# A change to a kernel

A Trainium2 kernel in raw Bass. Each change is traced through the code before it is run; then its result is given, and at the end why.

## The inputs

From the reference program:

~~~python
D_MODEL = 1024
BATCH = 1
SEQ = 1024
DEPTH = 1
EPS = 1e-6
MEM_LEN = 256
SSM_WIDTH = D_MODEL // 2
SSM_GROUP = 16
SSM_GROUPS = SSM_WIDTH // SSM_GROUP
SSM_STATE = 64
SGU_WIDTH = D_MODEL // 2
SGU_HEADS = 4
SGU_HEAD_DIM = SGU_WIDTH // SGU_HEADS
CHUNK = 128
XA_HEADS = 4
XA_HEAD_DIM = 128
XA_WIDTH = XA_HEADS * XA_HEAD_DIM
N_BRANCHES = 3
BRANCH_WIDTH = 512
IN_COLS = SSM_WIDTH + 2 * SGU_WIDTH + XA_WIDTH
N_GROUPS = 8
EXPERTS_PER_GROUP = 8
N_EXPERTS = N_GROUPS * EXPERTS_PER_GROUP
TOP_K = 2
D_FF_EXPERT = D_MODEL // 2
MOE_BLOCK = 128
kernel_name = "hybrid_s5_gmlp_memxattn_hmoe"
~~~

The reference program's inputs, by name, type and shape:

~~~text
x: float32 [1, 1024, 1024]
mem: float32 [1, 256, 1024]
g_mix: float32 [1, 1024]
g_mem: float32 [1, 1024]
w_in: float32 [1, 1024, 2048]
w_gate: float32 [1, 1024, 3072]
b_gate: float32 [1, 3072]
lam_re: float32 [1, 32, 64]
lam_im: float32 [1, 32, 64]
log_dt: float32 [1, 32]
b_re: float32 [1, 32, 64, 16]
b_im: float32 [1, 32, 64, 16]
c_re: float32 [1, 32, 16, 64]
c_im: float32 [1, 32, 16, 64]
d_skip: float32 [1, 512]
w_glu: float32 [1, 512, 1024]
b_glu: float32 [1, 1024]
g_sgu: float32 [1, 512]
w_spatial: float32 [1, 4, 128, 128]
b_spatial: float32 [1, 4, 128]
w_kv: float32 [1, 1024, 1024]
w_branch: float32 [1, 3, 512, 1024]
w_out: float32 [1, 1024, 1024]
g_ffn: float32 [1, 1024]
w_group: float32 [1, 1024, 8]
b_group: float32 [1, 8]
w_router: float32 [1, 1024, 64]
b_router: float32 [1, 64]
w1: float32 [1, 64, 1024, 512]
w3: float32 [1, 64, 1024, 512]
w2: float32 [1, 64, 512, 1024]
g_final: float32 [1024]
~~~

## The kernel

This version passes the check below. Parts that the changes do not touch are left out, as marked.

~~~python
from contextlib import ExitStack
import math
import concourse.bass as bass
from concourse import mybir
F32 = mybir.dt.float32
I32 = mybir.dt.int32
U32 = mybir.dt.uint32
ALU = mybir.AluOpType
ACT = mybir.ActivationFunctionType
AX = mybir.AxisListType
P = 128
D = 1024
KD = D // P
T = 1024
NT = T // P
HALF = 512
MEM = 256
NM = MEM // P
W = 512
KW = W // P
HEADS = 4
G = 32
GH = 16
NP_ = 64
PAIRS = G // 2
STEP = 8
CH = T // STEP
QUADS = 4
QP = PAIRS // QUADS
NG, PER = 8, 8
E = NG * PER
# ... lines 32 to 40 left out
FIRST = 1000
ROUTES = E + NG
EPS = 1e-6
N_SSM, N_BIAS = 12, 6
UP_INC = 16 * 2
ANG, SIN, COS = 14, 30, 32
# ... lines 47 to 52 left out
    shape = list(x.shape)
    shape[axis] = n
# ... lines 55 to 68 left out
def program(nc, x, mem, g_mix, g_mem, w_in, w_gate, b_gate, lam_re, lam_im, log_dt, b_re, b_im,
# ... lines 70 to 72 left out
    with ctx:
        def sb(name, shape, dt=F32):
# ... lines 75 to 78 left out
        dve_bank = [ctx.enter_context(nc.psum_tensor(f"dve_bank{i}", [P, 512], F32)) for i in range(4)]
        norm_store = sb("norm_store", [P, KD * T])
        mid_store = sb("mid_store", [P, 8192])
# ... lines 82 to 86 left out
        rows_in = [rows_store[:, D * s:D * (s + 1)] for s in range(2)]
        rows_norm = [rows_store[:, D * s:D * (s + 1)] for s in (2, 3)]
        gain_a = sb("gain_a", [P, D])
# ... lines 90 to 100 left out
        meansq = sb("meansq", [P, NT + NM])
        root = sb("root", [P, NT + NM])
        var = sb("var", [P, NT + NM])
        rstd = sb("rstd", [P, NT + NM])
        consts = sb("consts", [P, 2])
# ... lines 106 to 113 left out
        gather_idx = sb("gather_idx", [CAP, 1], I32)
# ... lines 115 to 121 stand in the diff
        XC_turned = mid_store[:, 0:4096].rearrange("c (z q g s h) -> c z q s g h", z=2, q=QUADS, g=QP, s=STEP)
        YC = unit[5][:, :].rearrange("c (s z q g h) -> c z q s g h", s=STEP, z=2, q=QUADS, g=QP)
# ... lines 124 to 130 left out
        lam_v = unit[9][:, 2304:2304 + 60 * PAIRS].rearrange("p (n j) -> p n j", n=60)
# ... lines 132 to 134 left out
        c_raw = unit[9][:, 3552:3552 + 512].rearrange("q (n p) -> q n p", n=4)
# ... lines 136 to 148 left out
        ysT = unit[10][:, :].rearrange("p (k t) -> p k t", k=KW)
        ysT_phase = unit[10][:, :].rearrange("p (k c s) -> p k s c", k=KW, s=STEP)
# ... lines 151 to 157 stand in the diff
        kT = mid_store[:, 2048:3072].rearrange("p (h m) -> p h m", h=HEADS)
        vm = mid_store[:, 3072:4096].rearrange("p (m c) -> p m c", m=NM)
        v_rows = mid_store[:, 4096:8192].rearrange("p (i c) -> p i c", i=NT)
        qT, uT = tiles(7, KW), tiles(9, KW)
# ... lines 162 to 167 left out
        gates = [b[:, HALF * n:HALF * (n + 1)] for b in rows_norm for n in range(2)]
# ... lines 169 to 171 left out
        xfT = [unit[9][:, 1024 * s:1024 * (s + 1)].rearrange("p (k t) -> p k t", k=KD) for s in range(2)]
        w_route = unit[9][:, 2048:2048 + KD * ROUTES].rearrange("p (k r) -> p k r", k=KD)
        hot = unit[9][:, 2624:2624 + 2 * NT * E].rearrange("p (i c e) -> p i c e", i=NT, c=2)
        lower = unit[9][:, 3648:3776]
        ones = unit[9][:, 3776:3904]
# ... lines 177 to 185 left out
        now = spatialT[:, :, :].rearrange("p h t -> p (h t)")
        lg = now[:, 0:ROUTES]
        masked, trial = now[:, 72:136], now[:, 136:200]
        pick_now = now[:, 200:328].rearrange("p (c e) -> p c e", c=2)
# ... lines 190 to 196 stand in the diff
        w13 = [b[:, :].rearrange("p (w k n) -> p w k n", w=2, k=KD) for b in (norm_store, pair[5], mid_store, pair[8])]
# ... lines 198 to 215 left out
        act_filled, act_drained = sem("act_filled"), sem("act_drained")
        dve_filled, dve_drained = sem("dve_filled"), sem("dve_drained")
        act_step, dve_step, pool_step = sem("act_step"), sem("dve_step"), sem("pool_step")
        consts_made, masks_made = sem("consts_made"), sem("masks_made")
        x_loaded = [sem(f"x_loaded{s}") for s in range(2)]
        x_root, x_row_loaded = sem("x_root"), [sem(f"x_row{i}_loaded") for i in range(NT)]
        root_made = [sem(f"root_made{s}") for s in range(2)]
        row_normed = [sem(f"row_normed{s}") for s in range(2)]
        row_turned = [sem(f"row_turned{s}") for s in range(2)]
        gains_loaded, ssm_loaded, bias_loaded = sem("gains_loaded"), sem("ssm_loaded"), sem("bias_loaded")
        lam_loaded, dt_loaded = sem("lam_loaded"), sem("dt_loaded")
        gain_loaded = {n: sem(f"gain_{n}_loaded") for n in ("mem", "ffn", "final", "spatial")}
# ... lines 228 to 232 left out
        w_loaded = {n: sem(f"w_{n}_loaded") for n in
                    ("ssm", "glu", "k", "vm", "q", "v", "u", "out_lo", "out_hi", "route")}
# ... lines 235 to 237 left out
        sin_args, sin_made, tables_made, toep_made = (
            sem("sin_args"), sem("sin_made"), sem("tables_made"), sem("toep_made"))
        toep_cleared, results_cleared = sem("toep_cleared"), sem("results_cleared")
        skip_made, state_made, y_gelued = sem("skip_made"), sem("state_made"), sem("y_gelued")
# ... lines 242 to 245 left out
        table_cleared, routed, table_filled = sem("table_cleared"), sem("routed"), sem("table_filled")
# ... lines 247 to 261 left out
        act_jobs, dve_jobs = {}, {}
# ... lines 263 to 272 stand in the diff
                        ("branches", 6 * KD), ("out", 4 * NT))),
# ... lines 274 to 276 left out
        def job(jobs, name, i=0):
# ... lines 278 to 292 stand in the diff
            return job(dve_jobs, "attend", 6)
        def mixing_job(i):
            return job(dve_jobs, "attend", 16 + 4 * i if i < 4 else 25 + i)
# ... lines 296 to 304 stand in the diff
                for s in range(SLOTS):
# ... lines 306 to 315 left out
        block = ctx.enter_context(nc.Block())
# ... lines 317 to 326 stand in the diff
                                  ).then_inc(lam_loaded, 16)
# ... lines 328 to 334 stand in the diff
                                  ).then_inc(ssm_loaded, 16)
            for n, v in enumerate((c_re, c_im)):
                for z in range(2):
                    for g2 in range(2):
# ... lines 339 to 344 stand in the diff
            sp.dma_start(glu_bias[:, :], b_glu[0].rearrange("(m p) -> p m", p=P),
                          allow_slow_non_contiguous=True).then_inc(bias_loaded, 16)
            sp.dma_start(sgu_gain[:, :], g_sgu[0].rearrange("(m p) -> p m", p=P),
# ... lines 348 to 355 stand in the diff
                n = (STEP - s) * GH
                sp.dma_start(toep[s * GH:(s + 1) * GH, :, s * GH:P], KT[:, :, 0:n]).then_inc(toep_made, 16)
            sp.wait_ge(act_filled, jobs_end(act_jobs, "bin"))
            sp.dma_start(w_q, columns(w_in[0], 3 * W, W)).then_inc(w_loaded["q"], 16)
            sp.wait_ge(state_made, QUADS)
            mem_tiles = mem[0].rearrange("(i p) d -> i p d", p=P)
            for i in range(NM):
                sp.dma_start(rows_in[i][:, :], mem_tiles[i]).then_inc(x_loaded[i], 16)
            sp.wait_ge(dve_filled, jobs_end(dve_jobs, "o3"))
            sp.dma_start(w_glu_s, w_glu[0].rearrange("(k p) n -> p k n", p=P)).then_inc(w_loaded["glu"], 16)
# ... lines 366 to 372 stand in the diff
            sp.dma_start(w_u, columns(w_in[0], W, W)).then_inc(w_loaded["u"], 16)
# ... lines 374 to 378 left out
            def branch_weights(m, s):
                for i in range(3):
# ... lines 381 to 387 stand in the diff
                branch_weights(lambda a: a[s], s)
            sp.wait_ge(act_filled, u_job(NT - 1) + 1)
            w_out_rows = w_out[0].rearrange("(z k p) n -> z p k n", z=2, p=P)
            sp.dma_start(w_out_s[0], w_out_rows[0]).then_inc(w_loaded["out_lo"], 16)
# ... lines 392 to 468 left out
        def _(pool):
# ... lines 470 to 523 left out
            pool.wait_ge(skip_made, 2 * QUADS)
            pool.dma_start(lane_row[:, :], bc(b_spatial[0].rearrange("h t -> (h t)"), 0, P)
                           ).then_inc(gain_loaded["spatial"], 16)
            pool.wait_ge(dve_filled, jobs_end(dve_jobs, "o3"))
# ... lines 528 to 534 stand in the diff
                                    base=0, pattern=[[0, HEADS], [1, P]], channel_multiplier=-1
                                    ).then_inc(spatial_masked, 1)
            with pool.Fori(0, KD // 2) as t:
                for s in range(2):
                    pool.wait_ge(act_drained, t * 12 + (job(act_jobs, "gates", 6 * s + 6) - 12))
# ... lines 540 to 601 left out
        def _(pe):
            def act_bank_for(n):
                if n >= 4:
                    pe.wait_ge(act_drained, n - 3)
                return act_bank[n % 4]
            def dve_bank_for(n):
                if n >= 4:
                    pe.wait_ge(dve_drained, n - 3)
                return dve_bank[n % 4]
            def accumulate(out_, pairs, first=True):
                for n, (stationary, moving) in enumerate(pairs):
                    ins = nc.tensor.matmul(out_, stationary, moving, start=first and n == 0,
                                           stop=n == len(pairs) - 1)
                return ins
            def turn(bank, blocks, rows=P):
                for n, block_ in enumerate(blocks):
# ... lines 618 to 643 stand in the diff
                    bank = dve_bank_for(job(dve_jobs, "kernel", 2 * q + g2))
                    lanes = slice(64 * g2, 64 * g2 + 64)
                    for j in range(QP):
                        for r in range(2):
# ... lines 648 to 660 stand in the diff
                turn(bank, [Lmat[r][:, 2 * n + j].rearrange("p t h -> p (t h)") for j in range(2) for r in range(2)]
                     ).then_inc(act_filled, 1)
            pe.wait_ge(act_drained, jobs_end(act_jobs, "ssm_proj"))
            def chunk_in(q):
                for n in range(2):
                    bank = act_bank_for(job(act_jobs, f"in{q}", n))
                    turn(bank, [XC[:, PAIRS * n + QP * q + j] for j in range(QP)]).then_inc(act_filled, 1)
# ... lines 668 to 676 left out
            def chunk_out(q):
# ... lines 678 to 684 left out
                for g2 in range(2):
                    lanes = slice(64 * g2, 64 * g2 + 64)
                    for j in range(QP):
                        for r in range(2):
                            ins = nc.tensor.matmul(banks[g2][:, j * P:(j + 1) * P], state[r][lanes, j],
# ... lines 690 to 720 stand in the diff
            def glu(n):
# ... lines 722 to 724 left out
                accumulate(bank[:, :], [(w_glu_s[:, k, W + m * P:W + (m + 1) * P], moving[k]) for k in range(KW)]
                           ).then_inc(act_filled, 1)
# ... lines 727 to 739 left out
            pe.wait_ge(act_drained, jobs_end(act_jobs, "mem"))
            pe.wait_ge(dve_drained, jobs_end(dve_jobs, "mem"))
            pe.wait_ge(w_loaded["k"], 16)
            for h in range(HEADS):
                bank = act_bank_for(job(act_jobs, "k", h))
# ... lines 745 to 755 stand in the diff
                    for h in range(2):
                        ins = nc.tensor.matmul(bank[:, h * MEM:(h + 1) * MEM], qT[:, 2 * n + h, i * P:(i + 1) * P],
                                               kT[:, 2 * n + h], start=True, stop=True)
                    ins.then_inc(act_filled, 1)
            def mixing(i):
                bank = dve_bank_for(mixing_job(i))
                for h in range(HEADS):
# ... lines 763 to 769 stand in the diff
                for n in range(2):
                    bank = dve_bank_for(attend_job(i, n))
# ... lines 772 to 777 left out
                ins = accumulate(bank[:, :], [(w_u[:, k, m * P:(m + 1) * P], nT[:, k, z * HALF:(z + 1) * HALF])
                                              for k in range(KD)])
# ... lines 780 to 785 stand in the diff
                                               probsT[i % 2][:, 2 * h + m], start=m == 0, stop=m == 1)
                ins.then_inc(dve_filled, 1)
                if i == 1:
                    pe.wait_ge(spatial_loaded, 16)
                    bank = dve_bank_for(wT_job())
                    turn(bank, [spatial_raw[:, h] for h in range(HEADS)]).then_inc(dve_filled, 1)
# ... lines 792 to 798 left out
            with pe.Fori(0, KD // 2) as t:
                for s in range(2):
                    pe.wait_ge(gate_loaded[s], (t + 1) * 96)
                    for z in range(2):
                        cols = slice(z * HALF, (z + 1) * HALF)
                        for i in range(3):
# ... lines 805 to 810 left out
                            pe.wait_ge(dve_drained, t * 12 + (b - 3))
                            if n == 1:
                                pe.wait_ge(branch_b, NT)
                            ins = accumulate(dve_bank[b % 4][:, :], [(w_br_s[s][:, i, k], yT[i][:, k, cols]) for k in range(KW)])
                            ins.then_inc(dve_filled, 1)
# ... lines 816 to 822 stand in the diff
                    ins = accumulate(bank[:, :], [(mergedT[:, k, i * P:(i + 1) * P],
                                                   w_out_s[k // 4][:, k % 4, z * HALF:(z + 1) * HALF]) for k in range(KD)])
                    ins.then_inc(dve_filled, 1)
            def rank(i):
                pe.wait_ge(hot_made, 2 * i + 2)
                pe.wait_ge(masks_made, 4)
# ... lines 829 to 855 stand in the diff
            pe.sem_inc(tok_turned, 1)
            def turn_tokens(u):
                pe.wait_ge(tok_gathered, (u + 1) * 16)
                pe.nop(nofuse=True)
                turn(dve_bank[0], [xg[:, k * P:(k + 1) * P] for k in range(KD)], CAP).then_inc(tok_turned, 1)
# ... lines 861 to 883 left out
        def _(act):
# ... lines 885 to 889 left out
            def mean_root(src, dump, s, width=D):
                step(nc.scalar.activation(dump, src, ACT.Square, scale=width ** -0.5,
                                          accum_out=meansq[:, s:s + 1]))
                nc.scalar.activation(root[:, s:s + 1], meansq[:, s:s + 1], ACT.Sqrt, bias=consts[:, 0:1]
                                     ).then_inc(root_made[s], 1)
            def drain(name, i, dst, func=ACT.Copy, width=512, shape=None, bias=None):
                drain_job(job(act_jobs, name, i), dst, func, width, shape, bias)
            def drain_job(n, dst, func=ACT.Copy, width=512, shape=None, bias=None):
                act.wait_ge(act_filled, n + 1)
                src = act_bank[n % 4][:, 0:width]
                if shape:
                    src = src.rearrange(shape[0], **shape[1])
# ... lines 902 to 925 stand in the diff
            def chunk_in(q):
                if q == 0:
                    act.wait_ge(toep_made, 16 * STEP)
                if q >= 2:
# ... lines 930 to 965 stand in the diff
                m = n // 2
                if n == 6:
                    for i in range(NM):
                        drain("mem", i, memT[:, 0:4, i * P:(i + 1) * P], shape=("p (k m) -> p k m", dict(k=4)))
                if n >= 2:
                    act.wait_ge(dve_drained, glu_job(dve_jobs, "glu_a", n - 2) + 1)
                drain_job(glu_job(act_jobs, "glu_b", n), glu_gate[n % 2], ACT.Sigmoid,
# ... lines 973 to 980 stand in the diff
                    act.wait_ge(dve_filled, attend_job(i - 2, 1) + 1)
                act.wait_ge(max_made, i + 1)
                for h in range(HEADS):
                    n = score_job(i) + h // 2
                    ins = nc.scalar.activation(probs[b][:, h], act_bank[n % 4][:, (h % 2) * MEM:(h % 2 + 1) * MEM],
                                               ACT.Exp, bias=soft[:, b, 0, h:h + 1], scale=QK_SCALE,
                                               accum_out=soft[:, b, 1, h:h + 1])
# ... lines 988 to 993 stand in the diff
                z, m = i // KW, i % KW
                drain_job(u_job(i), uT[:, m, z * HALF:(z + 1) * HALF], ACT.Gelu_apprx_tanh)
            with act.Fori(0, KD // 2) as t:
                for n in range(12):
# ... lines 998 to 1003 left out
                    drained(nc.scalar.activation(gates[n % 4], act_bank[g % 4][:, :], ACT.Sigmoid,
                                                 bias=gate_bias_now[:, s, i:i + 1]))
# ... lines 1006 to 1058 left out
        def _(dve):
            v = nc.vector
            step = Steps(dve, dve_step)
            def inverse_root(a, b):
                at = slice(a, b)
                step(v.tensor_scalar(var[:, at], meansq[:, at], EPS, None, ALU.add))
                step(v.reciprocal(rstd[:, at], root[:, at]))
                step(v.tensor_tensor(var[:, at], var[:, at], rstd[:, at], ALU.mult))
                step(v.tensor_tensor(var[:, at], var[:, at], rstd[:, at], ALU.mult))
                step(v.tensor_scalar(var[:, at], var[:, at], -0.5, 1.5, ALU.mult, ALU.add))
                step(v.tensor_tensor(rstd[:, at], rstd[:, at], var[:, at], ALU.mult))
            def norm(dst, src, s, gain):
                return v.scalar_tensor_tensor(out=dst, in0=src, scalar=rstd[:, s:s + 1], in1=gain,
                                              op0=ALU.mult, op1=ALU.mult)
            dve.wait_ge(gains_loaded, 16)
            def drain(name, i, emit):
# ... lines 1075 to 1088 stand in the diff
                step(v.tensor_tensor(o, a, b, op))
            def ts(o, a, s1, op0, s2=None, op1=None):
                step(v.tensor_scalar(o, a, s1, s2, op0, op1) if op1 is not None else v.tensor_scalar(o, a, s1, None, op0))
# ... lines 1092 to 1251 left out
                drain("ysT", s // 2, lambda bank: v.tensor_copy(ysT_phase[:, :, s],
                                                                bank[:, :].rearrange("p (k c) -> p k c", k=KW)))
# ... lines 1254 to 1262 left out
                        drain("mem", i, lambda bank: v.tensor_copy(memT[:, 4:8, i * P:(i + 1) * P],
                                                                   bank[:, :].rearrange("p (k m) -> p k m", k=4)))
# ... lines 1265 to 1288 left out
            def drain_job(n, emit):
                dve.wait_ge(dve_filled, n + 1)
                emit(dve_bank[n % 4]).then_inc(dve_drained, 1)
# ... lines 1292 to 1344 left out
            def residual(i):
                s = i % 2
                dve.wait_ge(x_loaded[s], 16 * (2 + i // 2))
                for z in range(2):
                    n = out_job(i) + z
                    dve.wait_ge(dve_filled, n + 1)
                    cols = slice(z * HALF, (z + 1) * HALF)
                    v.tensor_tensor(rows_in[s][:, cols], dve_bank[n % 4][:, :], rows_in[s][:, cols], ALU.add
                                    ).then_inc(dve_drained, 1)
            def place(i):
                n = rank_job(i)
                dve.wait_ge(dve_filled, n + 1)
                rank = dve_bank[n % 4][:, 0:E]
                ins = v.tensor_tensor(pick_now, hot[:, i], bc(rank, 1, 2), ALU.mult)
                if i == NT - 1:
                    step(ins)
                else:
                    ins.then_inc(dve_drained, 1)
                    dve.wait_ge(dve_drained, n + 1)
                step(v.tensor_reduce(pos[:, i], pick_now, AX.X, ALU.add))
# ... lines 1365 to 1375 stand in the diff
                step(v.tensor_reduce(gtop, lg[:, 0:NG], AX.X, ALU.max))
# ... lines 1377 to 1381 left out
                for c in range(2):
# ... lines 1383 to 1385 left out
                    v.tensor_scalar(hot[:, i, c], rev, mark[:, c:c + 1], None, ALU.is_equal).then_inc(hot_made, 1)
                    dve.wait_ge(hot_made, 2 * i + c + 1)
                    if c == 0:
# ... lines 1389 to 1414 stand in the diff
                            ).then_inc(dve_drained, 1)
            dve.wait_ge(dve_drained, n + 1)
# ... lines 1417 to 1489 left out
~~~

## The check

Each version is built for the chip and then run in the instruction-level simulator with its race detector on. The run must end, and the outputs must be finite and agree with the reference within bounds. A version can fail by a data race, a semaphore race, a deadlock, NaN or inf, wrong values, a read of memory that it has not written, or a refusal by the build. The simulator fills memory that was never written with NaN and refuses most reads of bytes that still belong to an earlier tile.

## Change 1, to the kernel above

~~~diff
--- before.py
+++ after.py
@@ -115,7 +115,7 @@
         nT = norm_store[:, :].rearrange("p (k t) -> p k t", k=KD)
         nT_phase = norm_store[:, :].rearrange("p (k c s) -> p k s c", k=KD, s=STEP)
         h_late = norm_store[:, :].rearrange("p (i d) -> p i d", i=NT)
-        x_rows = mid_store[:, :].rearrange("p (i d) -> p i d", i=NT)
+        x_rows = [mid_store[:, D * ((i + 4) % NT):D * ((i + 4) % NT + 1)] for i in range(NT)]
         XC = mid_store[:, 0:4096].rearrange("c (g n) -> c g n", g=G)
         XC_phase = mid_store[:, 0:4096].rearrange("c (g s h) -> c s g h", g=G, s=STEP)
         XC_quad = mid_store[:, 0:4096].rearrange("c (z q n) -> c z q n", z=2, q=QUADS)
@@ -151,7 +151,7 @@
         def tiles(n, k):
             return unit[n][:, :].rearrange("p (k n) -> p k n", k=k)
         yT = [tiles(6, KW), tiles(9, KW), tiles(10, KW)]
-        w_ssm, w_glu_s = tiles(7, KD), tiles(4, KW)
+        w_ssm, w_glu_s = tiles(5, KD), tiles(4, KW)
         w_k, w_vm, w_q = tiles(5, KD), tiles(8, KD), tiles(8, KD)
         w_v, w_u = tiles(7, KD), tiles(4, KD)
         memT = mid_store[:, 0:2048].rearrange("p (k m) -> p k m", k=KD)
@@ -190,7 +190,7 @@
         gtop, gmark = now[:, 328:329], now[:, 329:330]
         penalty = now[:, 330:338]
         top, mark = now[:, 338:340], now[:, 340:342]
-        block_at, row_at = now[:, 342:344], now[:, 344:346]
+        block_at, row_base = now[:, 342:344], [now[:, 344 + 2 * n:346 + 2 * n] for n in range(2)]
         spatial_raw = mid_store[:, 0:512].rearrange("t (h s) -> t h s", h=HEADS)
         square_x = [b[:, :] for b in rows_norm]
         square_dump = now
@@ -263,10 +263,11 @@
         def plan(jobs, name, n):
             jobs[name] = sum(c for _, c in jobs.values()), n
         for family, rows in (
-            (act_jobs, (("x", NT), ("ssm_proj", STEP), ("v0", 1), ("bin", 8), ("in0", 2), ("in1", 2), ("v1", 4),
-                        ("in2", 2), ("in3", 2), ("v5", 1), ("ysT", STEP // 2), ("v6", 2), ("q", 2 * KW),
-                        ("glu_b", 6), ("mem", NM), ("glu_b6", 2), ("k", HEADS), ("vm", NM),
-                        ("scores", 2 * NT + 2 * KW), ("gates", 6 * KD), ("xfT", 2 * NT))),
+            (act_jobs, (("x0", 2), ("v0", 1), ("x2", 2), ("v1", 1), ("x4", 4), ("v2", 6), ("ssm_proj", STEP),
+                        ("bin", 8), ("in0", 2), ("in1", 2), ("q0", 2), ("in2", 2), ("in3", 2), ("q2", 1), ("q3", 1),
+                        ("q4", 1), ("ysT", STEP // 2), ("q5", 3),
+                        ("glu_b", 6), ("mem", NM), ("glu_b6", 2), ("k", HEADS), ("vm0", 1), ("s0", 2), ("vm1", 1),
+                        ("scores", 2 * NT - 2 + 2 * KW), ("gates", 6 * KD), ("xfT", 2 * NT))),
             (dve_jobs, (("x", NT), ("lam", 1), ("c", 1), ("kernel", 8), ("r0", 2), ("r1", 2), ("o0", 2), ("r2", 2),
                         ("o1", 2), ("r3", 2), ("o2", 2), ("o3", 2), ("ysT", STEP // 2),
                         ("glu_a", 6), ("mem", NM), ("glu_a6", 2), ("attend", 3 * NT + 1 + NT),
@@ -278,15 +279,18 @@
             return jobs[name][0] + i
         def jobs_end(jobs, name):
             return jobs[name][0] + jobs[name][1]
+        def x_job(i):
+            return job(act_jobs, f"x{0 if i < 2 else 2 if i < 4 else 4}", i - (0 if i < 2 else 2 if i < 4 else 4))
         def v_job(i):
-            return job(act_jobs, "v0") if i == 0 else job(act_jobs, f"v{1 if i < 5 else 5 if i < 6 else 6}",
-                                                          i - (1 if i < 5 else 5 if i < 6 else 6))
+            return job(act_jobs, f"v{i}") if i < 2 else job(act_jobs, "v2", i - 2)
+        def q_job(n):
+            return job(act_jobs, "q0", n) if n < 2 else job(act_jobs, f"q{n}") if n < 5 else job(act_jobs, "q5", n - 5)
         def glu_job(jobs, name, n):
             return job(jobs, name, n) if n < 6 else job(jobs, name + "6", n - 6)
         def score_job(i):
-            return job(act_jobs, "scores", 3 * i - 1 if i else 0)
+            return job(act_jobs, "scores", 3 * i - 3) if i else job(act_jobs, "s0")
         def u_job(i):
-            return job(act_jobs, "scores", 3 * i + 4 if i < NT - 1 else 3 * i + 2)
+            return job(act_jobs, "scores", 3 * i + 2 if i < NT - 1 else 3 * i)
         def attend_job(i, n=0):
             return job(dve_jobs, "attend", 3 * i + (i >= 2) + max(0, i - 4) + n)
         def wT_job():
@@ -296,9 +300,9 @@
         def out_job(i):
             return job(dve_jobs, "out", 2 * i if i < 2 else 4 * i - 3)
         def logits_job(i):
-            return job(dve_jobs, "out", 4 * i + 4 if i < NT - 1 else 4 * i + 2)
+            return job(dve_jobs, "out", 4 * i + 4 if i < NT - 1 else 4 * i + 1)
         def rank_job(i):
-            return job(dve_jobs, "out", 4 * i + 7 if i < NT - 2 else 29 + 2 * (i - NT + 2))
+            return job(dve_jobs, "out", 4 * i + 7 if i < NT - 2 else 4 * NT - 2 + (i - NT + 2))
         last_of = range(E - SLOTS, E)
         def each_unit(eng, body, enter=None):
             with eng.Fori(0, TURNS) as t:
@@ -317,10 +321,12 @@
         @block.sync
         def _(sp):
             x_tiles = x[0].rearrange("(i p) d -> i p d", p=P)
-            for i in range(NT):
-                sp.dma_start(x_rows[:, i], x_tiles[i]).then_inc(x_row_loaded[i], 16)
             def columns(w, a, n):
                 return w[:, a:a + n].rearrange("(k p) n -> p k n", p=P)
+            for i in range(NT):
+                if i == 4:
+                    sp.dma_start(w_v, columns(w_in[0], 2 * W, W)).then_inc(w_loaded["v"], 16)
+                sp.dma_start(x_rows[i], x_tiles[i]).then_inc(x_row_loaded[i], 16)
             for n, v in enumerate((lam_re, lam_im)):
                 for g2 in range(2):
                     sp.dma_start(lam_raw[:, n, 64 * g2:64 * g2 + 64], v[0].rearrange("(g j) p -> g j p", g=2)[g2]
@@ -328,7 +334,6 @@
             for g2 in range(2):
                 sp.dma_start(lam_v[64 * g2:64 * g2 + 64, 2], bc(log_dt[0].rearrange("(g j) -> g j", g=2)[g2], 0, 64),
                               allow_slow_non_contiguous=True).then_inc(dt_loaded, 16)
-            sp.dma_start(w_ssm, columns(w_in[0], 0, W)).then_inc(w_loaded["ssm"], 16)
             for n, v in enumerate((b_re, b_im)):
                 for g2 in range(2):
                     sp.dma_start(B_in[n][64 * g2:64 * g2 + 64], v[0].rearrange("(g j) p h -> g p j h", g=2)[g2]
@@ -339,6 +344,7 @@
                         sp.dma_start(c_raw[:, 2 * n + z, 64 * g2:64 * g2 + 64],
                                       v[0].rearrange("(g z j) h p -> z g (j h) p", z=2, g=2)[z, g2]
                                       ).then_inc(ssm_loaded, 16)
+            sp.dma_start(w_ssm, columns(w_in[0], 0, W)).then_inc(w_loaded["ssm"], 16)
             sp.dma_start(lane_row[:, :], bc(d_skip[0], 0, P)).then_inc(bias_loaded, 16)
             sp.dma_start(gate_bias[:, :, :], b_gate[0].rearrange("(i m p) -> p i m", i=3, p=P),
                           allow_slow_non_contiguous=True).then_inc(bias_loaded, 16)
@@ -348,8 +354,6 @@
                           allow_slow_non_contiguous=True).then_inc(bias_loaded, 16)
             sp.dma_start(route_bias[:, 0:NG], bc(b_group[0], 0, P)).then_inc(bias_loaded, 16)
             sp.dma_start(route_bias[:, NG:], bc(b_router[0], 0, P)).then_inc(bias_loaded, 16)
-            sp.wait_ge(act_filled, jobs_end(act_jobs, "ssm_proj"))
-            sp.dma_start(w_v, columns(w_in[0], 2 * W, W)).then_inc(w_loaded["v"], 16)
             sp.wait_ge(dve_drained, jobs_end(dve_jobs, "kernel"))
             sp.wait_ge(results_cleared, 16 * 4)
             for s in range(STEP):
@@ -366,7 +370,7 @@
             sp.wait_ge(act_filled, jobs_end(act_jobs, "ysT"))
             sp.wait_ge(dve_filled, jobs_end(dve_jobs, "ysT"))
             sp.dma_start(w_k, columns(w_kv[0], 0, W)).then_inc(w_loaded["k"], 16)
-            sp.wait_ge(act_filled, jobs_end(act_jobs, "q"))
+            sp.wait_ge(act_filled, jobs_end(act_jobs, "q5"))
             sp.dma_start(w_vm, columns(w_kv[0], W, W)).then_inc(w_loaded["vm"], 16)
             sp.wait_ge(act_filled, jobs_end(act_jobs, "glu_b6"))
             sp.wait_ge(dve_filled, jobs_end(dve_jobs, "glu_a6"))
@@ -381,7 +385,7 @@
                     sp.dma_start(w_br_s[s][:, i], m(branch_cols)[i]).then_inc(gate_loaded[s], 16)
             sp.wait_ge(act_filled, jobs_end(act_jobs, "k"))
             gate_weights(lambda a: a[1], 1)
-            sp.wait_ge(act_filled, jobs_end(act_jobs, "vm"))
+            sp.wait_ge(act_filled, jobs_end(act_jobs, "vm1"))
             gate_weights(lambda a: a[0], 0)
             sp.wait_ge(act_filled, score_job(NT - 1) + 2)
             for s in range(2):
@@ -528,7 +532,7 @@
             pool.dma_start(gain_b[:, :], bc(g_mem[0], 0, P)).then_inc(gain_loaded["mem"], 16)
             pool.wait_ge(dve_drained, jobs_end(dve_jobs, "glu_a6"))
             pool.dma_start(gain_a[:, :], bc(g_ffn[0], 0, P)).then_inc(gain_loaded["ffn"], 16)
-            pool.wait_ge(act_filled, jobs_end(act_jobs, "vm"))
+            pool.wait_ge(act_filled, jobs_end(act_jobs, "vm1"))
             pool.dma_start(spatial_raw, w_spatial[0].rearrange("h t s -> t h s")).then_inc(spatial_loaded, 16)
             pool.wait_ge(dve_drained, wT_job() + 1)
             nc.gpsimd.affine_select(out=spatialT[:, :, :], in_=spatialT[:, :, :], compare_op=ALU.is_ge, fill=0.0,
@@ -618,26 +622,41 @@
                     ins = nc.tensor.transpose(bank[:, n * rows:(n + 1) * rows], block_, ident[0:rows, 0:rows])
                 return ins
             pe.wait_ge(consts_made, 3)
-            for i in range(NT):
-                pe.wait_ge(row_normed[i % 2], i // 2 + 1)
-                bank = act_bank_for(job(act_jobs, "x", i))
-                turn(bank, [x_rows[:, i, k * P:(k + 1) * P] for k in range(4)]).then_inc(act_filled, 1)
-                bank = dve_bank_for(job(dve_jobs, "x", i))
-                turn(bank, [x_rows[:, i, k * P:(k + 1) * P] for k in range(4, 8)]).then_inc(dve_filled, 1)
-            pe.wait_ge(act_drained, NT)
-            pe.wait_ge(dve_drained, NT)
+            def x_turn(a, b):
+                for i in range(a, b):
+                    pe.wait_ge(row_normed[i % 2], i // 2 + 1)
+                    bank = act_bank_for(x_job(i))
+                    turn(bank, [x_rows[i][:, k * P:(k + 1) * P] for k in range(4)]).then_inc(act_filled, 1)
+                    bank = dve_bank_for(job(dve_jobs, "x", i))
+                    turn(bank, [x_rows[i][:, k * P:(k + 1) * P] for k in range(4, 8)]).then_inc(dve_filled, 1)
+            def v_tiles(a, b):
+                for i in range(a, b):
+                    pe.wait_ge(act_drained, x_job(i) + 1)
+                    pe.wait_ge(dve_drained, job(dve_jobs, "x", i) + 1)
+                    bank = act_bank_for(v_job(i))
+                    ins = accumulate(bank[:, :], [(nT[:, k, i * P:(i + 1) * P], w_v[:, k]) for k in range(KD)])
+                    ins.then_inc(act_filled, 1)
+            def ssm_proj(a, b):
+                for s in range(a, b):
+                    bank = act_bank_for(job(act_jobs, "ssm_proj", s))
+                    ins = accumulate(bank[:, :], [(nT_phase[:, k, s], w_ssm[:, k]) for k in range(KD)])
+                    ins.then_inc(act_filled, 1)
+            x_turn(0, 2)
+            pe.wait_ge(w_loaded["v"], 16)
+            v_tiles(0, 1)
+            x_turn(2, 4)
+            v_tiles(1, 2)
+            x_turn(4, NT)
             pe.wait_ge(lam_loaded, 16 * 4)
             bank = dve_bank_for(job(dve_jobs, "lam"))
             turn(bank, [lam_raw[:, n] for n in range(2)], PAIRS).then_inc(dve_filled, 1)
+            v_tiles(2, 5)
+            pe.wait_ge(ssm_loaded, 16 * N_SSM)
+            bank = dve_bank_for(job(dve_jobs, "c"))
+            turn(bank, [c_raw[:, n] for n in range(4)]).then_inc(dve_filled, 1)
+            v_tiles(5, NT)
             pe.wait_ge(w_loaded["ssm"], 16)
-            for s in range(STEP):
-                if s == 2:
-                    pe.wait_ge(ssm_loaded, 16 * N_SSM)
-                    bank = dve_bank_for(job(dve_jobs, "c"))
-                    turn(bank, [c_raw[:, n] for n in range(4)]).then_inc(dve_filled, 1)
-                bank = act_bank_for(job(act_jobs, "ssm_proj", s))
-                ins = accumulate(bank[:, :], [(nT_phase[:, k, s], w_ssm[:, k]) for k in range(KD)])
-                ins.then_inc(act_filled, 1)
+            ssm_proj(0, 3)
             pe.wait_ge(tables_made, 1)
             for q in range(QUADS):
                 for g2 in range(2):
@@ -648,13 +667,7 @@
                             ins = nc.tensor.matmul(bank[0:GH, j * P:(j + 1) * P], B_bar[r][lanes, q * QP + j],
                                                    CO[r][lanes, q * QP + j, 0:STEP], start=r == 0, stop=r == 1)
                     ins.then_inc(dve_filled, 1)
-            pe.wait_ge(w_loaded["v"], 16)
-            def v_tiles(a, b):
-                for i in range(a, b):
-                    bank = act_bank_for(v_job(i))
-                    ins = accumulate(bank[:, :], [(nT[:, k, i * P:(i + 1) * P], w_v[:, k]) for k in range(KD)])
-                    ins.then_inc(act_filled, 1)
-            v_tiles(0, 1)
+            ssm_proj(3, STEP)
             pe.wait_ge(states_in_made, 1)
             for n in range(8):
                 bank = act_bank_for(job(act_jobs, "bin", n))
@@ -690,31 +703,34 @@
                                                    CO[r][lanes, q * QP + j, 1:STEP + 1], start=False,
                                                    stop=r == 1, skip_group_check=True)
                     ins.then_inc(dve_filled, 1)
+            def q_part(a, b):
+                for n in range(a, b):
+                    h, z = n // 2, n % 2
+                    bank = act_bank_for(q_job(n))
+                    ins = accumulate(bank[:, :], [(w_q[:, k, h * P:(h + 1) * P], nT[:, k, z * HALF:(z + 1) * HALF])
+                                                  for k in range(KD)])
+                    ins.then_inc(act_filled, 1)
             chunk_in(0)
             chunk_in(1)
-            v_tiles(1, 5)
+            pe.wait_ge(w_loaded["q"], 16)
+            q_part(0, 2)
             pe.wait_ge(toep_made, 16 * STEP)
             chunk_out(0)
             chunk_in(2)
             chunk_out(1)
             chunk_in(3)
+            q_part(2, 3)
             chunk_out(2)
+            q_part(3, 4)
             chunk_out(3)
-            v_tiles(5, 6)
+            q_part(4, 5)
             pe.wait_ge(y_gelued, 2 * QUADS)
             for s in range(STEP):
                 jobs, bank_for, filled = (act_jobs, act_bank_for, act_filled) if s % 2 == 0 else (
                     dve_jobs, dve_bank_for, dve_filled)
                 bank = bank_for(job(jobs, "ysT", s // 2))
                 turn(bank, [YC_phase[:, s, k * P:(k + 1) * P] for k in range(KW)]).then_inc(filled, 1)
-            v_tiles(6, NT)
-            pe.wait_ge(w_loaded["q"], 16)
-            for h in range(HEADS):
-                for z in range(2):
-                    bank = act_bank_for(job(act_jobs, "q", 2 * h + z))
-                    ins = accumulate(bank[:, :], [(w_q[:, k, h * P:(h + 1) * P], nT[:, k, z * HALF:(z + 1) * HALF])
-                                                  for k in range(KD)])
-                    ins.then_inc(act_filled, 1)
+            q_part(5, 8)
             pe.wait_ge(act_drained, jobs_end(act_jobs, "ysT"))
             pe.wait_ge(dve_drained, jobs_end(dve_jobs, "ysT"))
             pe.wait_ge(w_loaded["glu"], 16)
@@ -745,11 +761,10 @@
                 ins = accumulate(bank[:, 0:MEM], [(w_k[:, k, h * P:(h + 1) * P], memT[:, k]) for k in range(KD)])
                 ins.then_inc(act_filled, 1)
             pe.wait_ge(w_loaded["vm"], 16)
-            for i in range(NM):
-                bank = act_bank_for(job(act_jobs, "vm", i))
+            def vm_part(i):
+                bank = act_bank_for(job(act_jobs, f"vm{i}"))
                 ins = accumulate(bank[:, :], [(memT[:, k, i * P:(i + 1) * P], w_vm[:, k]) for k in range(KD)])
                 ins.then_inc(act_filled, 1)
-            pe.wait_ge(act_drained, jobs_end(act_jobs, "vm"))
             def scores(i):
                 for n in range(2):
                     bank = act_bank_for(score_job(i) + n)
@@ -763,7 +778,10 @@
                     ins = nc.tensor.matmul(bank[:, h * P:(h + 1) * P], v_rows[:, i, h * P:(h + 1) * P],
                                            spatialT[:, h], start=True, stop=True)
                 ins.then_inc(dve_filled, 1)
+            vm_part(0)
+            pe.wait_ge(act_drained, jobs_end(act_jobs, "k"))
             scores(0)
+            vm_part(1)
             pe.wait_ge(w_loaded["u"], 16)
             for i in range(NT):
                 pe.wait_ge(probs_made, i + 1)
@@ -780,6 +798,8 @@
                 ins.then_inc(act_filled, 1)
                 bank = dve_bank_for(attend_job(i, 2))
                 pe.wait_ge(dve_drained, attend_job(i, 2))
+                if i == 0:
+                    pe.wait_ge(act_drained, jobs_end(act_jobs, "vm1"))
                 for h in range(HEADS):
                     for m in range(NM):
                         ins = nc.tensor.matmul(bank[:, h * P:(h + 1) * P], vm[:, m, h * P:(h + 1) * P],
@@ -816,7 +836,6 @@
             pe.wait_ge(merged, 2 * KD)
             pe.wait_ge(w_loaded["out_lo"], 16)
             pe.wait_ge(w_loaded["out_hi"], 16)
-            pe.wait_ge(w_loaded["route"], 32)
             def project(i):
                 for z in range(2):
                     bank = dve_bank_for(out_job(i) + z)
@@ -829,27 +848,34 @@
                 bank = dve_bank_for(rank_job(i))
                 for c in range(2):
                     nc.tensor.matmul(bank[:, 0:E], lower, hot[:, i, c], start=c == 0, stop=False)
+                if i == NT - 1:
+                    for c in range(2):
+                        nc.tensor.matmul(bank[:, 0:E], ones, hot[:, i - 1, c], start=False, stop=False)
                 ins = nc.tensor.matmul(bank[:, 0:E], ones, chosen, start=False, stop=True)
                 if i == NT - 1:
                     for c in range(2):
                         nc.tensor.matmul(bank[:, E:2 * E], ones, hot[:, i, c], start=c == 0, stop=False)
+                        nc.tensor.matmul(bank[:, E:2 * E], ones, hot[:, i - 1, c], start=False, stop=False)
                     ins = nc.tensor.matmul(bank[:, E:2 * E], ones, chosen, start=False, stop=True)
                 ins.then_inc(dve_filled, 1)
             project(0)
             for i in range(NT):
                 if i + 1 < NT:
                     project(i + 1)
-                if i:
-                    rank(i - 1)
                 pe.wait_ge(xf_made, i + 1)
                 for n in range(2):
                     bank = act_bank_for(job(act_jobs, "xfT", 2 * i + n))
                     ins = turn(bank, [rows_norm[i % 2][:, k * P:(k + 1) * P] for k in range(4 * n, 4 * n + 4)])
                     ins.then_inc(act_filled, 1)
+                if i and i < NT - 1:
+                    rank(i - 1)
+                if i == 0:
+                    pe.wait_ge(w_loaded["route"], 32)
                 pe.wait_ge(act_drained, job(act_jobs, "xfT", 2 * i + 2))
                 bank = dve_bank_for(logits_job(i))
                 ins = accumulate(bank[:, 0:ROUTES], [(xfT[i % 2][:, k], w_route[:, k]) for k in range(KD)])
                 ins.then_inc(dve_filled, 1)
+            rank(NT - 2)
             rank(NT - 1)
             pe.wait_ge(dve_drained, jobs_end(dve_jobs, "out"))
             pe.wait_ge(routed, 1)
@@ -902,24 +928,16 @@
                 kw = {"bias": bias} if bias is not None else {}
                 ins = nc.scalar.activation(dst, src, func, **kw)
                 drained(ins)
-            for q in range(2):
-                tiles_ = range(4 * q, 4 * q + 4)
-                for i in tiles_:
+            def squares(q):
+                for i in range(4 * q, 4 * q + 4):
                     act.wait_ge(x_row_loaded[i], 16)
-                    step(nc.scalar.activation(square_x[i % 2], x_rows[:, i], ACT.Square, scale=D ** -0.5,
+                    step(nc.scalar.activation(square_x[i % 2], x_rows[i], ACT.Square, scale=D ** -0.5,
                                               accum_out=meansq[:, i:i + 1]))
                 at = slice(4 * q, 4 * q + 4)
                 nc.scalar.activation(root[:, at], meansq[:, at], ACT.Sqrt, bias=consts[:, 0:1]).then_inc(x_root, 1)
-            for i in range(NT):
-                drain("x", i, nT[:, 0:4, i * P:(i + 1) * P], shape=("p (k t) -> p k t", dict(k=4)))
-            for s in range(STEP):
-                drain("ssm_proj", s, XC_phase[:, s], shape=("c (g h) -> c g h", dict(g=G)))
-                if s == 0:
-                    act.wait_ge(sin_args, 1)
-                    nc.scalar.activation(lam_v[:, SIN:SIN + 2], lam_v[:, ANG:ANG + 2], ACT.Sin, scale=0.5
-                                         ).then_inc(sin_made, 1)
-                    nc.scalar.activation(lam_v[:, COS:COS + 2], lam_v[:, ANG:ANG + 2], ACT.Sin, scale=0.5,
-                                         bias=consts[:, 1:2]).then_inc(sin_made, 1)
+            def x_turned(a, b):
+                for i in range(a, b):
+                    drain_job(x_job(i), nT[:, 0:4, i * P:(i + 1) * P], shape=("p (k t) -> p k t", dict(k=4)))
             def v_tiles(a, b):
                 for i in range(a, b):
                     drain_job(v_job(i), v_rows[:, i], ACT.Gelu_apprx_tanh)
@@ -930,36 +948,58 @@
                     act.wait_ge(dve_filled, jobs_end(dve_jobs, f"o{q - 2}"))
                 for n in range(2):
                     drain(f"in{q}", n, UT[q % 2][:, 4 * n:4 * n + 4], shape=("p (g c) -> p g c", dict(g=4)))
+            squares(0)
+            x_turned(0, 2)
+            squares(1)
             v_tiles(0, 1)
+            x_turned(2, 4)
+            v_tiles(1, 2)
+            x_turned(4, NT)
+            v_tiles(2, 3)
+            act.wait_ge(sin_args, 1)
+            nc.scalar.activation(lam_v[:, SIN:SIN + 2], lam_v[:, ANG:ANG + 2], ACT.Sin, scale=0.5
+                                 ).then_inc(sin_made, 1)
+            nc.scalar.activation(lam_v[:, COS:COS + 2], lam_v[:, ANG:ANG + 2], ACT.Sin, scale=0.5,
+                                 bias=consts[:, 1:2]).then_inc(sin_made, 1)
+            v_tiles(3, NT)
+            for s in range(STEP):
+                drain("ssm_proj", s, XC_phase[:, s], shape=("c (g h) -> c g h", dict(g=G)))
             for n in range(8):
                 drain("bin", n, BinT[:, 2 * n:2 * n + 2], shape=("p (j r q) -> p j r q", dict(j=2, r=2)))
+            def q_part(a, b):
+                for n in range(a, b):
+                    drain_job(q_job(n), qT[:, n // 2, (n % 2) * HALF:(n % 2 + 1) * HALF])
+                    step(nc.scalar.activation(square_dump, v_rows[:, n], ACT.Square, scale=W ** -0.5,
+                                              accum_out=meansq[:, n:n + 1]))
+            def gelu(q):
+                for z in range(2):
+                    act.wait_ge(dve_drained, job(dve_jobs, f"o{q}", z) + 1)
+                    nc.scalar.activation(YC[:, z, q], XC_turned[:, z, q], ACT.Gelu_apprx_tanh).then_inc(y_gelued, 1)
             chunk_in(0)
             chunk_in(1)
-            v_tiles(1, 5)
+            act.wait_ge(act_drained, v_job(NT - 1) + 1)
+            act.wait_ge(table_cleared, 16)
+            q_part(0, 2)
             chunk_in(2)
             chunk_in(3)
             act.wait_ge(dve_filled, jobs_end(dve_jobs, "r3"))
-            for q in range(QUADS):
-                for z in range(2):
-                    act.wait_ge(dve_drained, job(dve_jobs, f"o{q}", z) + 1)
-                    nc.scalar.activation(YC[:, z, q], XC_turned[:, z, q], ACT.Gelu_apprx_tanh).then_inc(y_gelued, 1)
-            v_tiles(5, 6)
+            gelu(0)
+            q_part(2, 3)
+            gelu(1)
+            q_part(3, 4)
+            gelu(2)
+            gelu(3)
+            q_part(4, 5)
             for s in range(0, STEP, 2):
                 drain("ysT", s // 2, ysT_phase[:, :, s], shape=("p (k c) -> p k c", dict(k=KW)))
-            v_tiles(6, NT)
-            act.wait_ge(act_drained, v_job(NT - 1) + 1)
-            act.wait_ge(table_cleared, 16)
-            for n in range(2 * KW):
-                drain("q", n, qT[:, n // 2, (n % 2) * HALF:(n % 2 + 1) * HALF])
-                if n == 2:
-                    for i in range(NM):
-                        act.wait_ge(x_loaded[i], 16)
-                        step(nc.scalar.activation(rows_norm[i][:, :], rows_in[i][:, :], ACT.Square, scale=D ** -0.5,
-                                                  accum_out=meansq[:, NT + i:NT + i + 1]))
-                        nc.scalar.activation(root[:, NT + i:NT + i + 1], meansq[:, NT + i:NT + i + 1], ACT.Sqrt,
-                                             bias=consts[:, 0:1]).then_inc(root_made[i], 1)
-                step(nc.scalar.activation(square_dump, v_rows[:, n], ACT.Square, scale=W ** -0.5,
-                                          accum_out=meansq[:, n:n + 1]))
+            q_part(5, 6)
+            for i in range(NM):
+                act.wait_ge(x_loaded[i], 16)
+                step(nc.scalar.activation(rows_norm[i][:, :], rows_in[i][:, :], ACT.Square, scale=D ** -0.5,
+                                          accum_out=meansq[:, NT + i:NT + i + 1]))
+                nc.scalar.activation(root[:, NT + i:NT + i + 1], meansq[:, NT + i:NT + i + 1], ACT.Sqrt,
+                                     bias=consts[:, 0:1]).then_inc(root_made[i], 1)
+            q_part(6, 8)
             nc.scalar.activation(root[:, 0:NT], meansq[:, 0:NT], ACT.Sqrt, bias=consts[:, 0:1]).then_inc(v_root, 1)
             act.wait_ge(bias_loaded, 16 * N_BIAS)
             for n in range(8):
@@ -973,8 +1013,7 @@
                           bias=glu_bias[:, KW + m:KW + m + 1])
             for h in range(HEADS):
                 drain("k", h, kT[:, h], width=MEM)
-            for i in range(NM):
-                drain("vm", i, vm[:, i])
+            drain("vm0", 0, vm[:, 0])
             def exponents(i):
                 b = i % 2
                 if i >= 2:
@@ -988,6 +1027,7 @@
                     if h % 2:
                         drained(ins)
             exponents(0)
+            drain("vm1", 0, vm[:, 1])
             for i in range(NT):
                 if i + 1 < NT:
                     exponents(i + 1)
@@ -1075,14 +1115,24 @@
                 n = job(dve_jobs, name, i)
                 dve.wait_ge(dve_filled, n + 1)
                 return emit(dve_bank[n % 4]).then_inc(dve_drained, 1)
-            for q in range(2):
-                dve.wait_ge(x_root, q + 1)
-                inverse_root(4 * q, 4 * q + 4)
-                for i in range(4 * q, 4 * q + 4):
-                    norm(x_rows[:, i], x_rows[:, i], i, gain_a[:, :]).then_inc(row_normed[i % 2], 1)
-            for i in range(NT):
-                drain("x", i, lambda bank: v.tensor_copy(nT[:, 4:8, i * P:(i + 1) * P],
-                                                         bank[:, :].rearrange("p (k t) -> p k t", k=4)))
+            def x_norms(a, b):
+                for i in range(a, b):
+                    norm(x_rows[i], x_rows[i], i, gain_a[:, :]).then_inc(row_normed[i % 2], 1)
+            def x_turned(a, b):
+                for i in range(a, b):
+                    drain("x", i, lambda bank: v.tensor_copy(nT[:, 4:8, i * P:(i + 1) * P],
+                                                             bank[:, :].rearrange("p (k t) -> p k t", k=4)))
+            dve.wait_ge(x_root, 1)
+            inverse_root(0, 4)
+            x_norms(0, 2)
+            x_turned(0, 1)
+            x_norms(2, 3)
+            x_turned(1, 2)
+            x_norms(3, 4)
+            dve.wait_ge(x_root, 2)
+            inverse_root(4, NT)
+            x_norms(4, NT)
+            x_turned(2, NT)
             def L(n, m=1):
                 return lam_v[:, n] if m == 1 else lam_v[:, n:n + m]
             def tt(o, a, b, op):
@@ -1365,11 +1415,12 @@
                 ts(block_at, pos[:, i], CAP / 2 - 0.5, ALU.subtract, 1.0 / CAP, ALU.mult)
                 ts(block_at, block_at, ROUND, ALU.add)
                 ts(block_at, block_at, ROUND, ALU.subtract, float(1 - CAP * COLS), ALU.mult)
+                row_at = row_base[i % 2]
                 mac(row_at, pos[:, i], float(COLS), row_at)
                 tt(row_at, row_at, block_at, ALU.add)
                 v.tensor_copy(table_row[:, :, i], row_at).then_inc(tile_routed, 1)
                 dve.wait_ge(tile_routed, i + 1)
-                if i < NT - 1:
+                if i < NT - 2:
                     for c in range(2):
                         tt(chosen, chosen, hot[:, i, c], ALU.add)
             def choose(i):
@@ -1389,26 +1440,31 @@
                         mac(masked, hot[:, i, c], -3e38, masked)
                 ts(exp_in[:, i * NG:(i + 1) * NG], lg[:, 0:NG], gtop, ALU.subtract)
                 tt(exp_in[:, 64 + i:65 + i], top[:, 1:2], top[:, 0:1], ALU.subtract)
-                ts(row_at, mark, -float(T), ALU.mult, float(T * FIRST), ALU.add)
+                ts(row_base[i % 2], mark, -float(T), ALU.mult, float(T * FIRST), ALU.add)
             step(v.memset(chosen, 0.0))
             dve.wait_ge(masks_made, 4)
-            residual(0)
-            for i in range(NT):
+            def row_norm(i):
                 s = i % 2
                 dve.wait_ge(root_made[s], 2 + i // 2)
                 inverse_root(s, s + 1)
                 norm(rows_norm[s].rearrange("p (k q) -> p k q", k=KD), rows_in[s].rearrange("p (q k) -> p k q", k=KD),
                      s, gain_a[:, :].rearrange("p (q k) -> p k q", k=KD)).then_inc(xf_made, 1)
-                if i + 1 < NT:
+            residual(0)
+            for i in range(NT):
+                if i < NT - 1:
+                    row_norm(i)
                     residual(i + 1)
-                if i:
-                    place(i - 1)
+                    if i:
+                        place(i - 1)
+                if i == NT - 2:
+                    row_norm(NT - 1)
                 n = logits_job(i)
                 dve.wait_ge(dve_filled, n + 1)
                 v.tensor_tensor(lg, dve_bank[n % 4][:, 0:ROUTES], route_bias[:, :], ALU.add).then_inc(dve_drained, 1)
                 dve.wait_ge(dve_drained, n + 1)
                 choose(i)
             v.tensor_copy(route_mark[:, :], exp_in[:, 71:72]).then_inc(group_max, 1)
+            place(NT - 2)
             place(NT - 1)
             n = rank_job(NT - 1)
             v.tensor_scalar(n_units, dve_bank[n % 4][:, E:2 * E], CAP / 2 - 0.5, 1.0 / CAP, ALU.add, ALU.mult
~~~

### Trace

1. The hunks, in order.
   - `x_rows` becomes a list at mid_store block (i+4)%8. `w_ssm` moves from unit 7 to unit 5. `row_at` becomes two `row_base` pairs at now[344:348].
   - act_jobs is re-planned; `x_job`, `q_job`, `score_job`, `u_job`, `logits_job` and `rank_job` change.
   - sync: w_v is loaded between x rows 3 and 4, w_ssm after the c_raw loads. The w_v wait goes. Names become "q5" and "vm1", also on pool.
   - PE: x turns, v tiles, ssm_proj and q tiles are interleaved. vm is split around scores(0), with a vm1 wait at the first attend.
   - PE router: the route wait moves, ranks move after the xfT turns, and the last two ranks come after the last logits, the very last with extra `hot[:, i - 1]` matmuls.
   - ACT and DVE follow the new orders. `place(NT-2)` comes after the last choose.

2. Act job numbers: x0 is 0-1, v0 2, x2 3-4, v1 5, x4 6-9, v2 10-15, ssm_proj 16-23, bin 24-31, in0 32-33, in1 34-35, q0 36-37, in2 38-39, in3 40-41, q2 42, q3 43, q4 44, ysT 45-48, q5 49-51, glu_b from 52. The old sum to glu_b is 8+8+1+8+2+2+4+2+2+1+4+2+8 = 52. After glu_b6, old k, vm and scores make 4+2+24 = 30; new 4+1+2+1+22 = 30. So the unchanged gate loops with `t * 12` keep their base. PE and ACT both follow this order up to glu.

3. Does v_rows overwrite live x rows? x_rows[0] is 4096:5120, x_rows[3] is 7168:8192, x_rows[4] is 0:1024. v_rows[i] is 4096+512i. v0 and v1 lie in x_rows[0]. Drain v0 waits act_filled 3, posted after the x0 and x1 turns. v2-v3 lie in x_rows[1]; v4-v7 in x_rows[2] and [3], turned before job 5. Matmuls complete in program order, as the Trainium skill's TensorE page states, so act_filled covers the dve-bank turns too. XC (0:4096) is first written at job 16, after `x_turn(4, NT)`. Closed.

4. Does a v tile read nT too soon? It waits `x_job(i) + 1` and `job(dve_jobs, "x", i) + 1`. For i=0: act_drained 1, dve_drained 1. i=1: 2 and 2. i=2: x_job 3, so 4 and 3. i=7: 10 and 8, so ssm_proj follows every nT write.

5. Startup cycle? DVE: norms 0-1, drain x0, norm 2, drain x1, norm 3, x_root 2. ACT reaches `squares(1)` after draining jobs 0-1, which PE fills from row_normed alone. The x rows 4-7 loads wait on nothing. PE row 2 needs row_normed[0] ≥ 2, which DVE gives after x0. PE v1 needs dve_drained 2, given before norm 3. The chain advances.

6. Sin placement: ACT waits sin_args after job 10. PE turns lam before v2, and v4 (job 12) needs only act_drained 9, so lam and c are both reachable without the Sin. v7 (job 15) needs 12, met after it. DVE drains x 2-7 then lam; those turns precede. ssm_proj 0-2 (jobs 16-18) need 13-15 drained, all v drains. The DVE jobs stay x, lam, c, kernel. No cycle.

7. w_ssm in unit 5: ssm_proj(3, STEP) reads it before PE fills job 24, and the printed later writer of unit 5 is YC, by gelu behind `jobs_end(dve_jobs, "r3")`. w_k is loaded after ysT is filled. Other unit 5 tenants before YC are in the left-out view lines. Unit 7 now receives w_v at the start, where w_ssm stood before; qT (unit 7) is written from job 36, after all v matmuls (job 15), and the old code kept w_v live there past ysT.

8. q during the scan: PE waits w_q; sync loads it after act_filled of bin, following toep DMAs that need only kernel drains and results_cleared. Job 38 (in2) needs 35 drained. The in2 drain waits o0 filled, which PE gives with chunk_out(0) before chunk_in(2). in3 waits o1, also before. q2 (job 42) needs 39, in2's first drain. ACT then waits r3 (in chunk_in(3)), gelu(0), q2, gelu(1), q3 (after chunk_out(2)), gelu(2), gelu(3) (after chunk_out(3)), q4. PE fills q4 before waiting y_gelued 8. No cycle. ACT now meets `table_cleared` before in2; the pool's clearing lines are left out, but the printed pool tail from the `skip_made` wait contains none up to the gates loop.

9. Square dumps: `q_part` writes `now` behind `table_cleared`, reads v_rows after act_drained 16, and overwrites meansq[0:8], whose x values DVE used before the rows were normed and turned. The mem squares move to after q5, still before any glu drain; x_loaded does not depend on them.

10. vm split: k, vm0, s0 (two), vm1, then scores. PE runs vm0, waits k drained, scores(0), vm1; ACT drains vm0, exponents(0), vm1. vm1 needs only k3 drained for its bank. score_job(1) is scores+0, u_job(0) +2, score_job(2) +3, score_job(7) +18, u_job(6) +20, u_job(7) +21: 22 jobs. The attend matmul reads both vm tiles after act_drained of vm1. spatial_raw (0:512) waits act_filled of vm1, so memT is no longer read. exponents(0) can now overlap vm1's read of memT and w_vm; where `probs` lies is left out.

11. Router numbers: project(0) 0-1, project(1) 2-3, logits0 4; i=1: 5-6, rank0 7, logits1 8; i=3: 13-14, rank2 15, logits3 16; i=6: 25-26, rank5 27, logits6 28; i=7: logits7 29, rank6 30, rank7 31. DVE drains: residual(7) 25-26, place(5) 27, logits6 28, logits7 29, place(6) 30, place(7) and n_units 31. They agree, 32 in all.

12. Rank values: `if i < NT - 2` leaves chosen at hot 0..5 after place(5). rank(6) waits hot_made 14, which choose(6) posts after place(5), and needs exactly hot 0..5. rank(7) adds hot[6] by ones: correct. The count sums hot[7], hot[6] and chosen. `start=c == 0` comes first in columns E:2E, and the first group is finished, so clearing the bank's bits per the Trainium skill's PSUM page loses nothing. No write to chosen follows place(5).

13. row_base: choose(6) writes pair 0, choose(7) pair 1, place(6) reads 0, place(7) reads 1. Earlier, place(i-1) precedes choose(i). Columns 344:348 of a 512-wide `now` lie beyond the other router views in the printed lines.

14. `row_norm(7)` before logits6: rows_norm[1] was last turned for row 5, before project(7), which residual(7) waited for. root_made[1] ≥ 5 needs ACT's mean of row 7. Even if ACT first drains xfT 6, PE makes those turns after xf_made 7 alone, before rank(5). rank(5) waits hot_made 12, from choose(5), already past. No cycle. w_route is awaited before logits0, its first reader, and that wait also precedes every rank.

15. Nothing printed fails. The riskiest new access is the v drain into bytes of x_rows[0..3], closed by act_filled 3 after x0-x1 and act_filled 6 after x2-x3. What stays open is unseen aliasing: unit 5 before YC, and probs against memT. The forecast is a pass.

Verdict before the run: it passes the check (chance of passing: 83 in 100).

### Result

The version passed the check. It also gave the right result on a Trainium2 chip.

## Why change 1 passed

A near version failed with a data race:

~~~text
RaceCondition: Single-core race (core 0)
WRITE(mid_store) without proper synchronization with prior op WRITE(mid_store) which is DVE instruction #19, but this WRITE is only synchronized with DVE instructions through #9.
[cut]
~~~

From that version to this one (the hunks that bear on the fault; 5 others are left out):

~~~diff
--- before.py
+++ after.py
@@ -116,5 +116,5 @@
         nT_phase = norm_store[:, :].rearrange("p (k c s) -> p k s c", k=KD, s=STEP)
         h_late = norm_store[:, :].rearrange("p (i d) -> p i d", i=NT)
-        x_rows = mid_store[:, :].rearrange("p (i d) -> p i d", i=NT)
+        x_rows = [mid_store[:, D * ((i + 4) % NT):D * ((i + 4) % NT + 1)] for i in range(NT)]
         XC = mid_store[:, 0:4096].rearrange("c (g n) -> c g n", g=G)
         XC_phase = mid_store[:, 0:4096].rearrange("c (g s h) -> c s g h", g=G, s=STEP)
~~~

The riskiest place is the early Gelu drain of v tile 0 into `v_rows`, while later x rows are still unprocessed. `v_rows` is `mid_store[:, 4096:8192]`, so v tile 0 writes 4096:4608. In this version `x_rows = [mid_store[:, D * ((i + 4) % NT):D * ((i + 4) % NT + 1)] for i in range(NT)]` puts x row 0 at 4096:5120. Its norm precedes the turn that PE completes before v tile 0, and ACT waits for that tile. Rows 4 to 7 lie in 0:4096, which no v tile touches.

The near version kept row i in block i, so 4096:5120 was row 4. Counting DVE instructions from 1, and assuming none unseen come first: `inverse_root(0, 4)` is 1 to 6, norms 0 and 1 are 7 and 8, the x 0 drain is 9, norm 2 is 10, the x 1 drain is 11, norm 3 is 12, the second `inverse_root` is 13 to 18, and norm 4 is 19. PE waited `dve_drained` for the x 0 drain only. That matches "DVE instruction #19" and "through #9". The message cuts off the writer's name; it is likely the v tile 0 drain. The deciding rule, that two writes to the same bytes need an ordering, comes from the message.

The trace in hindsight. The forecast was right. Step 3 decided it: it placed `v_rows` over x rows 0 to 3 and closed that by the turns; step 4 adds the `dve_drained` waits. Its numbers recount: job 2 waits for 3, job 5 for 6. Step 8 rested on unseen pool lines for `table_cleared`, step 7 on unseen unit 5 views, step 10 on the unseen place of `probs`. The pass, in the simulator and on the chip, gives no sign of a fault in any of them; the simulator's race detector reported none there.

To carry over. When work that writes a shared buffer is moved ahead of the remaining producers, map each early write to the old occupant of those bytes and check that the waits cover that occupant's last write as well as its last read.
